# A change to a kernel

A Trainium2 kernel in Tile. Each change is traced through the code before it is run; then its result is given, and at the end why.

## The inputs

From the reference program:

~~~python
D_MODEL = 1024
BATCH = 1
SEQ = 1024
DEPTH = 2
GRID_W = 64
CTX_LEN = 256
N_MIXERS = 2
EPS = 1e-6
S5_GC = 16
S5_G = D_MODEL // S5_GC
S5_P = 64
MLA_H = 16
MLA_NOPE = 64
MLA_ROPE = 32
MLA_V = 64
MLA_QL = D_MODEL // 2
MLA_KVL = D_MODEL // 4
MLA_QK = MLA_NOPE + MLA_ROPE
ROPE_BASE = 10000.0
Q_BLOCK = 128
FFN_HIDDEN = ((8 * D_MODEL + 3 * 256 - 1) // (3 * 256)) * 256
kernel_name = 'hybrid_s5_mla_adaln_prefix_trunk'
_drawn_inputs = setup_inputs
def setup_inputs(seed: int = 0) -> dict:
    key = jax.random.key(seed)
    ks = iter(jax.random.split(key, 64))
    f32 = jnp.float32
    D = D_MODEL
    NA = (DEPTH + 1) // 2
    NB = DEPTH // 2
    def nrm(shape, scale):
        return jax.random.normal(next(ks), shape, f32) * scale
    n = jnp.arange(S5_P, dtype=f32)
    return {
        'x': nrm((BATCH, SEQ, D), 1.0),
        'c': nrm((BATCH, D), 1.0),
        'ctx': nrm((BATCH, CTX_LEN, D), 1.0),
        'c_ctx': nrm((D,), 1.0),
        'mod_w': nrm((DEPTH, D, 6 * D), 0.5 * D ** -0.5),
        'mod_b': nrm((DEPTH, 6 * D), 0.02),
        'norm_mix': 1.0 + nrm((DEPTH, D), 0.02),
        'norm_ffn': 1.0 + nrm((DEPTH, D), 0.02),
        'ffn_w_in': nrm((DEPTH, D, 2 * FFN_HIDDEN), D ** -0.5),
        'ffn_w_out': nrm((DEPTH, FFN_HIDDEN, D), FFN_HIDDEN ** -0.5),
        's5_w_in': nrm((NA, D, D), D ** -0.5),
        's5_A_re': -0.5 + nrm((NA, 2, S5_G, S5_P), 0.01),
        's5_A_im': math.pi * n + nrm((NA, 2, S5_G, S5_P), 0.01),
        's5_log_step': jax.random.uniform(next(ks), (NA, 2, S5_G), f32, math.log(1e-3), math.log(1e-1)),
        's5_B_re': nrm((NA, 2, S5_G, S5_P, S5_GC), (2 * S5_GC) ** -0.5),
        's5_B_im': nrm((NA, 2, S5_G, S5_P, S5_GC), (2 * S5_GC) ** -0.5),
        's5_C_re': nrm((NA, 2, S5_G, S5_GC, S5_P), S5_P ** -0.5),
        's5_C_im': nrm((NA, 2, S5_G, S5_GC, S5_P), S5_P ** -0.5),
        's5_D': nrm((NA, D), 1.0),
        's5_w_glu': nrm((NA, D, 2 * D), D ** -0.5),
        's5_w_out': nrm((NA, D, D), D ** -0.5),
        'mla_w_in': nrm((NB, D, MLA_QL + MLA_KVL + MLA_ROPE), D ** -0.5),
        'mla_q_a_norm': 1.0 + nrm((NB, MLA_QL), 0.02),
        'mla_kv_a_norm': 1.0 + nrm((NB, MLA_KVL), 0.02),
        'mla_w_q_b': nrm((NB, MLA_QL, MLA_H * MLA_QK), MLA_QL ** -0.5),
        'mla_w_kv_b': nrm((NB, MLA_KVL, MLA_H * (MLA_NOPE + MLA_V)), MLA_KVL ** -0.5),
        'mla_q_norm': 1.0 + nrm((NB, MLA_QK), 0.02),
        'mla_k_norm': 1.0 + nrm((NB, MLA_QK), 0.02),
        'mla_w_o': nrm((NB, MLA_H * MLA_V, D), (MLA_H * MLA_V) ** -0.5),
    }
def setup_inputs(seed=0):
    import zlib
    import numpy as np
    out = dict(_drawn_inputs(seed))
    spreads = {}
    factors = {'ctx': 7.948,
     'c_ctx': 3.31,
     'norm_mix': 8.0,
     'norm_ffn': 6.52,
     's5_A_re': 8.0,
     's5_A_im': 3.028,
     's5_log_step': 3.649,
     's5_B_re': 4.44,
     's5_B_im': 4.391,
     's5_C_re': 4.298,
     's5_C_im': 4.118,
     'mla_q_a_norm': 8.0,
     'mla_kv_a_norm': 8.0,
     'mla_w_q_b': 2.831,
     'mla_q_norm': 8.0,
     'mla_k_norm': 8.0}
    for name, (base, spread) in spreads.items():
        noise = np.random.default_rng([zlib.crc32(name.encode()), seed]).standard_normal(out[name].shape)
        drawn = base * np.exp(spread * noise) if base else spread * noise
        out[name] = __import__('jax').numpy.asarray(drawn.astype(out[name].dtype))
    for name, factor in factors.items():
        out[name] = (out[name] * factor).astype(out[name].dtype)
    return out
~~~

## The kernel

This version passes the check below. Parts that the changes do not touch are left out, as marked.

~~~python
import math
import numpy as np
import concourse.bass as bass
import concourse.tile as tile
from concourse import mybir
F32 = mybir.dt.float32
F32R = mybir.dt.float32r
I32 = mybir.dt.int32
AF = mybir.ActivationFunctionType
ALU = mybir.AluOpType
AX = mybir.AxisListType
PSUM = bass.MemoryType.PSUM
DRAM = bass.MemoryType.DRAM
D = 1024
SEQ = 1024
CTX = 256
TB = 8
JC = CTX // TB
JL = SEQ // TB
J = JC + JL
TOK = CTX + SEQ
HID = 2816
NH = HID // 128
G = 64
P = 64
C16 = 16
HEADS = 16
QK = 96
EPS = 1e-6
GRID_W = 64
ROPE = 32
ROPE_BASE = 10000.0
MAGIC = 12582912.0
TWO_PI_DOWN = 6.283185
# ... lines 35 to 38 left out
SCALE = QK ** -0.5
def _units(w):
    k, n = w.shape
    return np.ascontiguousarray(
        w.reshape(k // 128, 128, n // 128, 128).transpose(2, 1, 0, 3)).reshape(n // 128, 128, k)
def _swap_index():
    i = np.arange(ROPE).reshape(2, 2, ROPE // 4)
    return i[:, ::-1].reshape(-1)
def _rope_rows():
    half = ROPE // 2
    n = np.arange(SEQ)
    row = (n // GRID_W).astype(np.float32)
    col = (n % GRID_W).astype(np.float32)
    inv = np.float32(ROPE_BASE) ** (-np.arange(0, half, 2, dtype=np.float32) / np.float32(half))
    ang = np.stack([row[:, None] * inv, col[:, None] * inv], axis=1).astype(np.float32)
    cos, sin = np.cos(ang), np.sin(ang)
    c = np.stack([cos, cos], axis=2).reshape(SEQ, ROPE).T
    s = np.stack([-sin, sin], axis=2).reshape(SEQ, ROPE).T
    order = (8 * np.arange(JL)[None, :] + np.arange(TB)[:, None]).reshape(-1)
    return c[:, order].astype(np.float32), s[:, order].astype(np.float32)
# ... lines 59 to 114 left out
    def twice(u, v):
        return np.concatenate([u, v]).reshape(128, -1)
# ... lines 117 to 136 left out
    kv = a["mla_w_kv_b"][0].reshape(CTX, HEADS, 128)
# ... lines 138 to 150 left out
def trunk(tc, I, out, dbg=None):
# ... lines 152 to 155 left out
        def __init__(self, e):
            self.e = e
        def __getattr__(self, n):
            f = getattr(self.e, n)
            def call(*a, **k):
                r = f(*a, **k)
                if pinned:
                    tc.keep_in_program_order(r)
                return r
            return call
    V, S, Q, T, D_ = (Engine(e) for e in (nc.vector, nc.scalar, nc.gpsimd, nc.tensor, nc.sync))
    dma = D_.dma_start
    def mul(o, a, b, e=V):
        e.tensor_tensor(o, a, b, op=ALU.mult)
    def add(o, a, b, e=V):
        e.tensor_tensor(o, a, b, op=ALU.add)
    def sub(o, a, b, e=V):
        e.tensor_tensor(o, a, b, op=ALU.subtract)
    def ts(o, a, s1, s2, o0, o1, e=V):
        e.tensor_scalar(o, a, s1, s2, op0=o0, op1=o1)
    def copy(o, a):
        S.activation(o, a, AF.Copy)
    def split(h, l, x):
        S.activation(h, x, AF.Copy)
        V.tensor_tensor(l, x, h.bitcast(F32), op=ALU.subtract)
    def split_in(h, l, e):
        l32 = l.bitcast(F32)
        copy(h, l32)
        sub(l, l32, h.bitcast(F32), e)
    opened = []
    def pool(name, bufs=1, side="left", space=None):
        kw = {} if space is None else {"space": space}
        cm = tc.tile_pool(name=name, bufs=bufs, side=side, reuse_waits="tile", **kw)
        p = cm.__enter__()
        opened.append((p, cm))
        return p
    def close(*ps):
        for p in ps:
            i = [k for k, (q, _) in enumerate(opened) if q is p][0]
            opened.pop(i)[1].__exit__(None, None, None)
    def finish():
        for p in [q for q, _ in reversed(opened)]:
            close(p)
        dcm.__exit__(None, None, None)
    cp = pool("root")
    wp = pool("w", 3)
    dcm = tc.tile_pool(name="dr", bufs=1, space=DRAM)
    dp = dcm.__enter__()
    pp = None
    def psA():
        return pp.tile([128, 2, 512], F32, name="psA", tag="psA", bufs=2)
    def psB(n=4):
        return pp.tile([128, 512], F32, name="psB", tag="psB", bufs=n)
    def load_w(ap, n):
        raw = wp.tile([128, 1024], F32, name="wr", tag="wr")
        h = wp.tile([128, 1024], F32R, name="wh", tag="wh")
        l = wp.tile([128, 1024], F32R, name="wl", tag="wl")
        dma(raw[:, :n * 128], ap)
        split(h[:, :n * 128], l[:, :n * 128], raw[:, :n * 128])
        return h, l
    def weights(specs):
        raws = []
        def ahead(k):
            while len(raws) < min(k, len(specs)):
                ap, n = specs[len(raws)]
                raws.append(wp.tile([128, 1024], F32, name="wr", tag="wr"))
                dma(raws[-1][:, :n * 128], ap)
        def get(i=[0]):
            ahead(i[0] + 3)
            raw, n = raws[i[0]], specs[i[0]][1]
            i[0] += 1
            h = wp.tile([128, 1024], F32R, name="wh", tag="wh")
            l = wp.tile([128, 1024], F32R, name="wl", tag="wl")
            split(h[:, :n * 128], l[:, :n * 128], raw[:, :n * 128])
            return h, l
        ahead(2)
        return get
    def mm3(outs, w, xs, nk, ks=None):
        h, l = w
        for k in range(nk) if ks is None else ks:
            wk = slice(k * 128, k * 128 + 128)
            for i, (ww, part) in enumerate(((l, 0), (h, 1), (h, 0))):
                for n, o in enumerate(outs):
                    T.matmul(o, ww[:, wk], xs(k, n)[part],
                             start=(k == 0 and i == 0), stop=(k == nk - 1 and i == 2))
    def const(name, w, p=cp):
        t = p.tile([128, w], F32, name=name)
        dma(t, I[name])
        return t
    ident = const("ident", 128)
# ... lines 246 to 249 left out
    gm = const("gm", 9)
    rsel = const("rsel", 4)
    eps = cp.tile([128, 1], F32, name="eps")
    V.memset(eps, EPS)
    hpi = cp.tile([128, 1], F32, name="hpi")
    V.memset(hpi, math.pi / 2)
    magic = cp.tile([128, 1], F32, name="magic")
    V.memset(magic, MAGIC)
    modv = [cp.tile([128, 48, 2], F32, name=f"mod{l}") for l in range(2)]
    amul = cp.tile([128, 4, 8, 2], F32, name="amul")
    def mod_bias(l, i0, i1):
        add(modv[l][:, i0:i1, :], modv[l][:, i0:i1, :],
            modb[:, l * 48 + i0:l * 48 + i1, None].to_broadcast([128, i1 - i0, 2]))
    def mod_gain(l, half):
        i = (1 if half == 0 else 4) * 8
        n = 2 * l + half
        V.scalar_tensor_tensor(amul[:, n], modv[l][:, i:i + 8, :], 1.0,
                               gn[:, n * 8:n * 8 + 8, None].to_broadcast([128, 8, 2]),
                               op0=ALU.add, op1=ALU.mult)
    def mshift(l, half, ft, v):
        return modv[l][:, (0 if half == 0 else 24) + ft, v:v + 1]
    def mgate(l, half, ft, v):
        return modv[l][:, (16 if half == 0 else 40) + ft, v:v + 1]
    def square(o, x):
        S.activation(o, x, AF.Square)
    def rstd_of(p, acc, dim, ncol, nsub, pst, r=None):
        pt = pst()
        w = ncol // nsub
        for n in range(nsub):
            T.matmul(pt[:, n, :w], ones, acc[:, n * w:n * w + w], start=True, stop=True)
        if r is None:
            r = p.tile([128, 640], F32, name="rst", tag="nr", bufs=1)[:, :ncol]
        S.activation(acc.rearrange("p (n w) -> p n w", n=nsub), pt[:, :nsub, :w], AF.Sqrt,
                     bias=eps, scale=1.0 / dim)
        V.reciprocal(r, acc)
        return r
    def modnorm(p, xs, ncol, nsub, ranges, l, half, outs, pst, nb=3, spare=None):
        acc = spare[0] if spare else p.tile([128, ncol], F32, name="acc", tag="nacc", bufs=1)
        for f in range(8):
            if f == 0:
                square(acc, xs[0])
            else:
                sq = spare[f] if spare else p.tile([128, ncol], F32, name="sq", tag="ns", bufs=nb)
# ... lines 293 to 298 left out
        for ft in range(8):
            t = xs[ft] if spare else p.tile([128, ncol], F32, name="nt", tag="ns", bufs=nb)
# ... lines 301 to 306 left out
            yield
    def step(g, n=1):
        for _ in range(n):
            if g is not None:
                next(g, None)
    def mixed(t):
        return t.rearrange("p (t j) -> p t j", j=J)
    R0 = ((lambda t: mixed(t)[:, :, 0:JC], 1), (lambda t: mixed(t)[:, :, JC:J], 0))
    RL = ((lambda t: t, 0),)
    def hl_of(tiles, w):
        return lambda k, n: (tiles[k][:, 0, n * w:n * w + w], tiles[k][:, 1, n * w:n * w + w])
    ubd = [dp.tile([TB, C16, 8, J], F32, name=f"ub{f}") for f in range(8)]
    ybd = [dp.tile([128, TOK], F32, name=f"yb{f}") for f in range(8)]
    ktd = [dp.tile([4, 32, 240], F32, name=f"kd{f}") for f in range(16)]
    xld = dp.tile([128, 8, SEQ], F32, name="xld")
    qd = dp.tile([HEADS, 2, 128, 512], F32, name="qd")
    kd = dp.tile([HEADS, 128, TOK], F32, name="kdr")
    vd = dp.tile([HEADS, 128, 10, 64], F32, name="vd")
    rkd = dp.tile([8, 10, 2, 128], F32, name="rkd")
    rsd = dp.tile([HEADS, SEQ], F32, name="rsd")
    od = dp.tile([HEADS, 2, 128, 512], F32, name="od")
# ... lines 328 to 330 left out
    GD = 2 * G
    r8 = sl.tile([128, GD], F32, name="r8")
    f8 = sp.tile([128, GD], F32, name="f8")
    bp = [sp.tile([128, TB, GD], F32, name=n) for n in ("bpr", "bpi")]
    cpw = [sp.tile([128, TB, GD], F32, name=n) for n in ("cpr", "cpi")]
    bb1 = sp.tile([128, GD + 1, C16], F32, name="bb1")
    bb2 = sp.tile([128, GD, C16], F32, name="bb2")
    sg = const("sg", 3, sp)
    def frac(o, y, n):
        ts(n, y, MAGIC, MAGIC, ALU.add, ALU.subtract)
        sub(o, y, n)
    def trig(c, s, f, a, scale=TWO_PI_DOWN):
        S.activation(a, f, AF.Abs)
        S.activation(s, f, AF.Sin, scale=scale)
        S.activation(c, a, AF.Sin, scale=-TWO_PI_DOWN, bias=hpi)
    def mod_first(st):
        cT = st.tile([128, 8, 2], F32, name="cT")
        dma(cT.rearrange("p a b -> p (a b)"), I["cT"])
        S.activation(cT, cT, AF.Silu)
        m2 = st.tile([128, 512], F32, name="m2")
        Q.memset(m2, 0.0)
        pts = [psB() for _ in range(4)]
        for k in range(8):
            mw = st.tile([128, 2048], F32, name="mw", bufs=3)
# ... lines 355 to 360 left out
        pt = psB()
# ... lines 362 to 367 left out
    def discretise(st):
        W = GD
        def small(name, dt=F32):
            return st.tile([128, W], dt, name=name)
# ... lines 372 to 377 left out
        def tanh_exp(o, x):
            S.activation(t1, x, AF.Tanh, scale=0.5)
            ts(t2, t1, -1.0, 1.0, ALU.mult, ALU.add)
            V.reciprocal(t2, t2)
            ts(t1, t1, 1.0, 1.0, ALU.mult, ALU.add)
            mul(o, t1, t2)
# ... lines 384 to 403 left out
        pr = st.tile([128, 9, W], F32, name="pr")
        pi = st.tile([128, 9, W], F32, name="pi")
# ... lines 406 to 416 left out
        m1 = st.tile([128, 8, W], F32, name="m1")
        m3_ = st.tile([128, 8, W], F32, name="m3")
# ... lines 419 to 429 left out
        def by_d(t, d):
            return t.rearrange("p t (r d) -> p t r d", d=2)[:, :, :, d]
# ... lines 432 to 458 left out
        for g0 in range(0, GD, gh):
            b1 = st.tile([128, gh, C16], F32, name="b1")
            b2 = st.tile([128, gh, C16], F32, name="b2")
            tb = st.tile([128, gh, C16], F32, name="tb")
# ... lines 463 to 475 left out
    def load_x(p, c):
        x = p.tile([128, 8, 640], F32, name="xc", bufs=1)
        for f in range(0, 8, 2):
            dma(x[:, f:f + 2], I["xT"][:, f:f + 2, c * 640:c * 640 + 640])
        return x
    def w_in_norm(p, xc):
        acc = p.tile([128, 640], F32, name="acc", tag="nacc", bufs=1)
        square(acc, xc[:, 0])
        for f in range(1, 8):
            sq = p.tile([128, 640], F32, name="sq", tag="ns", bufs=3)
            square(sq, xc[:, f])
            add(acc, acc, sq, (V, Q)[f % 2])
        yield
        r = rstd_of(p, acc, D, 640, 2, psA)
        for f in range(8):
            mul(xc[:, f], xc[:, f], r, (V, Q)[f % 2])
        yield
    def w_in_mod(xc, f):
        t = xc[:, f]
        for view, v in R0:
            ts(view(t), view(t), amul[:, 0, f, v:v + 1], mshift(0, 0, f, v), ALU.mult, ALU.add)
    def w_in_split(xc, f):
        o = hp.tile([128, 2, 640], F32R, name="h")
        split(o[:, 0], o[:, 1], xc[:, f])
        return o
    def w_in_mm(c, h, beside):
        for m in range(8):
            w = load_w(I["swi"][m], 8)
            pt = psA()
            mm3([pt[:, 0, :320], pt[:, 1, :320]], w, hl_of(h, 320), 8)
            ut = hp.tile([128, 640], F32, name="ut", bufs=2)
            copy(ut.rearrange("p (n w) -> p n w", n=2), pt[:, :, :320])
            for t in range(4):
                dma(ubd[m][4 * c + t].rearrange("c g j -> g c j"), ut[:, t * J:t * J + J])
            beside(m)
# ... lines 511 to 525 left out
    def beside(m):
        step(g)
        if m == 3:
            for f in range(8):
                w_in_mod(x, f)
# ... lines 531 to 542 left out
    def load_c(q):
        c = ge.tile([128, 2, 8, C16], F32, name="cc", bufs=3)
        dma(c.rearrange("p a b c -> p a (b c)"), I["c12"][q])
        coef[q] = c
    def sign_c(q):
        c = coef[q]
        S.activation(c[:, 0], c[:, 0], AF.Copy, scale=sg[:, 1:2])
    sh = [128, 4, TB, C16]
    def stack_a(k):
        k0 = 4 * k
        c = coef[k // 2][:, :, 4 * (k % 2):4 * (k % 2) + 4]
        def pw(t):
            return t.rearrange("p t g -> p g t")[:, k0:k0 + 4, :, None].to_broadcast(sh)
        def cf(t):
            return t[:, :, None, :].to_broadcast(sh)
        def one(name, p_, x1, x2, op, e, p, nb):
            u = ge.tile(sh, F32, name="su", tag="su" + name, bufs=1)
            a = p.tile(sh, F32, name=name, tag=name, bufs=nb)
            mul(a, pw(p_[0]), cf(x1), e)
            mul(u, pw(p_[1]), cf(x2), e)
            e.tensor_tensor(a, a, u, op=op)
            return a.rearrange("p g t c -> p g (t c)")
        bs = one("sb", bp, bb1[:, k0:k0 + 4], bb2[:, k0:k0 + 4], ALU.add, Q, ge, 2)
        cs = one("sc", cpw, c[:, 0], c[:, 1], ALU.subtract, V, gp, 7)
        cw = gp.tile([128, 4, 128], F32, name="cw", bufs=7)
# ... lines 568 to 570 left out
    def stack_b(k):
# ... lines 572 to 576 left out
        pt = psB()
        for s in range(4):
            T.transpose(pt[:, s * 128:s * 128 + 128], bs[:, s], ident)
        bt = gp.tile([128, 4, 192], F32, name="bt", bufs=4)
# ... lines 581 to 586 left out
            def b2(d):
                kk = 4 * k + 2 * gi + d
                return bb1[:, kk:kk + 2, :].rearrange("p a b -> p (a b)")
# ... lines 590 to 596 left out
    def lag_out(q):
        kt = gp.tile([128, 240], F32, name="kt", bufs=1)
        copy(kt, pks.pop(q)[:, :240])
        V.scalar_tensor_tensor(kt[:, 112:128], dmask, dk[:, q:q + 1], kt[:, 112:128], op0=ALU.mult, op1=ALU.add)
        dma(ktd[q].rearrange("s c k -> (s c) k"), kt)
    def lag_in(q):
        mt = gp.tile([128, 4, 128], F32, name="mt", bufs=3)
        for t in range(TB):
            dma(mt[16 * t:16 * t + 16],
                ktd[q][:, 0:16, 16 * (7 - t):16 * (7 - t) + 128].rearrange("g c k -> c g k"))
        mts[q] = mt
    def load_u(ft):
        ug = gp.tile([128, 8, J], F32, name="ug")
        dma(ug, ubd[ft].rearrange("t c g j -> (t c) g j"))
        return ug
    ugs, gys, tab, tys = {}, {}, {}, {}
    NPC, NW, NGY = 2, 2, 2
    sh4 = [128, 4, J]
    def tables_a(n):
        ty = wp.tile([128, 1024], F32, name="ty", tag="wr")[:, :4 * J].rearrange("p (a b) -> p a b", a=4)
        tn = wp.tile([128, 1024], F32, name="tn", tag="wh")[:, :4 * J].rearrange("p (a b) -> p a b", a=4)
        for i in range(4):
            S.activation(ty[:, i], idx[:, (i % 2) * J:(i % 2) * J + J], AF.Copy, scale=f8[:, 4 * n + i:4 * n + i + 1])
        S.activation(tn, ty, AF.Identity, bias=magic)
        tys[n] = ty, tn
    def tables_b(n):
        ty, tn = tys[n]
        V.scalar_tensor_tensor(ty, tn, MAGIC, ty, op0=ALU.subtract, op1=ALU.subtract)
    def tables_c(n):
        ty, tn = tys.pop(n)
        tcs = gp.tile(sh4, F32, name="tcs", bufs=4)
        tsn = gp.tile(sh4, F32, name="tsn", bufs=4)
        trig(tcs, tsn, ty, tn, sg[:, 2:3])
        tab[n] = tcs, tsn
# ... lines 631 to 650 left out
    def in_products(n):
        bt, ug = stb[n][0], ugs[n // 4]
        va = []
        for sw in range(2):
            v = psA()
            for i in range(4):
                T.matmul(v[:, i // 2, (i % 2) * J:(i % 2) * J + J], bt[:, i, 64 * sw:64 * sw + 128],
                         ug[:, (2 * n + i // 2) % 8], start=True, stop=True)
            va.append(v)
        return va
    def in_turn(n, va):
        pq = []
        for v, t, nm in zip(va, tab[n], ("pc", "pq")):
            p_ = gt.tile(sh4, F32, name=nm, tag=nm, bufs=NPC)
            mul(p_.rearrange("p (g d) j -> p g (d j)", g=2), v[:, :, :2 * J],
                t.rearrange("p (g d) j -> p g (d j)", g=2))
            pq.append(p_)
        return pq
    def in_sum(pq):
        w = gt.tile([128, 4, J + 1], F32, name="ww", bufs=NW)
        add(w[:, :, :J], pq[0], pq[1], Q)
        copy(w[:, 1::2, J:J + 1], w[:, 1::2, 0:1])
        z = wp.tile([128, 1024], F32, name="zz", tag="wl")[:, :4 * J].rearrange("p (a b) -> p a b", a=4)
        Q.memset(z[:, 0::2, 0:1], 0.0)
        Q.memset(z[:, 1::2, JC - 1:JC], 0.0)
        return w, z
    def scans(n, w, z):
        def scan(o, x_, i, init):
            m_ = o.shape[-1]
            V.tensor_tensor_scan(o, r8[:, 4 * n + i:4 * n + i + 1].to_broadcast([128, m_]), x_,
                                 init, op0=ALU.mult, op1=ALU.add)
        for i in (1, 3):
            scan(z[:, i, 0:JC - 1][:, ::-1], w[:, i, 1:JC][:, ::-1], i, 0.0)
        for i in (0, 2):
            scan(z[:, i, 1:J], w[:, i, 0:J - 1], i, 0.0)
        for i in (1, 3):
            scan(z[:, i, JC:J][:, ::-1], w[:, i, JC + 1:J + 1][:, ::-1], i, z[:, i, 0:1])
    def turn_back(n, z):
        qc = gt.tile(sh4, F32, name="qc", bufs=2)
        qs = gt.tile(sh4, F32, name="qs", bufs=2)
        mul(qc, z, tab[n][0])
        mul(qs, z, tab[n][1])
        return qc, qs
    def out_products(n, rot):
        _, cs, cw = stb.pop(n)
        ug, mt = ugs[n // 4], mts[n // 2]
        py = psB()
        for gi in range(2):
            o = py[:, gi * J:gi * J + J]
            T.matmul(o, mt[:, (2 * n + gi) % 4], ug[:, (2 * n + gi) % 8], start=True, stop=False)
            for d in range(2):
                for i in range(2):
                    T.matmul(o, (cs, cw)[i][:, 2 * gi + d], rot[i][:, 2 * gi + d],
                             start=False, stop=d == 1 and i == 1)
        return py
    def out_copy(n, py):
        f = n // 4
        if n % 4 == 0:
            gys[f] = gt.tile([128, 8, J], F32, name="gy", bufs=NGY)
        gl = (2 * n) % 8
        copy(gys[f][:, gl:gl + 2], py[:, :2 * J].rearrange("p (g j) -> p g j", g=2))
    def store_y(f_):
        dst = ybd[f_].rearrange("(g c) (t j) -> t c g j", g=8, t=TB)
        for t in range(TB):
            dma(dst[t], gys[f_][16 * t:16 * t + 16])
# ... lines 716 to 764 left out
    def tA():
        return hA.tile([128, 2, 640], F32R, name="ha", tag="ha")
    def raw_y(c, ft):
        o = tA()
        dma(o[:, 1].bitcast(F32), ybd[ft][:, 640 * c:640 * c + 640])
        return o
# ... lines 771 to 775 left out
    x = xp.tile([128, 8, TOK], F32, name="x")
    hB = pool("hB", 9)
    s0 = pool("s0")
    sbc = s0.tile([128, 2, 1024], F32, name="sbc")
    def mod_row(l, i, vecs=(0, 1)):
        w = wp.tile([128, 1024], F32, name="wr", tag="wr")
        dma(w, I["mt0"][i - 16] if l == 0 else I["mt1"][i])
        for v in vecs:
            scr = s0.tile([128, 1024], F32, name="scr", tag="scr", bufs=1)
            V.scalar_tensor_tensor(scr, w, 1.0, sbc[:, v, :], op0=ALU.mult, op1=ALU.mult,
                                   accum_out=modv[l][:, i, v:v + 1])
    def tB():
        return hB.tile([128, 2, 640], F32R, name="hb", tag="hb")
    def norm0(p, c, l, half, h, new, spare=None):
        def outs(ft):
            h.append(new())
            return h[-1]
        return modnorm(p, [x[:, f, c * 640:c * 640 + 640] for f in range(8)], 640, 2, R0, l, half, outs, psA, 3, spare)
    def resid0(m, pv, c0, half):
        for n in range(2):
            for v, js in ((1, slice(0, JC)), (0, slice(JC, J))):
                xv = mixed(x[:, m, c0 + n * 320:c0 + n * 320 + 320])[:, :, js]
                V.scalar_tensor_tensor(xv, mixed(pv[:, n])[:, :, js], mgate(0, half, m, v), xv,
                                       op0=ALU.mult, op1=ALU.add)
    def halves(t):
        return t.rearrange("p (n w) -> p n w", n=2)
    def gelu_y(o):
        y = s0.tile([128, 640], F32, name="gy", tag="gy", bufs=2)
        S.activation(y, o[:, 1].bitcast(F32), AF.Gelu_apprx_tanh)
        split(o[:, 0], o[:, 1], y)
    def load_gy(c, out_):
        for ft in range(8):
            o = raw_y(c, ft)
            gelu_y(o)
            out_.append(o)
            yield
# ... lines 812 to 815 left out
    for c in range(2):
        av = []
        for m in range(8):
# ... lines 819 to 825 left out
            sg = s0.tile([128, 2, 320], F32, name="sg", tag="sg", bufs=2)
# ... lines 827 to 852 left out
        for m in range(8):
            wt = load_w(I["swo"][m], 8)
            pt = psA()
            mm3([pt[:, 0, :320], pt[:, 1, :320]], wt, hl_of(av, 320), 8)
            step(bg, rate)
            resid0(m, pt[:, :, :320], c * 640, 0)
    if dbg.get("stop") == 2:
        dma(dbg["x"], x)
        return finish()
    GROUPS = (5, 5, 6, 6)
    def ffn(p, new, l, h, nsub, w, resid_to, pst, extra=lambda i: None, bg=None):
        def hidden(i):
            pts = []
            for m in (i, NH + i):
                wt = load_w(I[f"fi{l}"][m], 8)
                pt = pst()
                mm3([pt[:, n, :w] for n in range(nsub)], wt, hl_of(h, w), 8)
                pts.append(pt[:, :nsub, :w])
            sg = p.tile([128, nsub, w], F32, name="sg", tag="sg", bufs=2)
            S.activation(sg, pts[0], AF.Silu)
            mul(sg, pts[1], sg)
            o = new()
            split(o[:, 0].rearrange("p (n w) -> p n w", n=nsub),
                  o[:, 1].rearrange("p (n w) -> p n w", n=nsub), sg)
            extra(i)
            return o
        def project(i0, tiles):
            n_ = len(tiles)
            last = i0 + n_ == NH
            for m in range(8):
                wt = load_w(I[f"fo{l}"][m][:, i0 * 128:(i0 + n_) * 128], n_)
                pt = pst()
                mm3([pt[:, n, :w] for n in range(nsub)], wt, hl_of(tiles, w), n_)
                if last:
                    step(bg)
                resid_to(m, pt[:, :nsub, :w], last)
        i0 = 0
        pend = None
        for gsz in GROUPS:
# ... lines 892 to 894 left out
            for i in range(1, gsz):
                tiles.append(hidden(i0 + i))
                if i0 + gsz == NH:
                    step(bg)
            pend = (i0, tiles)
            i0 += gsz
        project(*pend)
        step(bg, 13)
    h1, h2, h3 = [], [], []
    def extra0(i):
        mod_row(1, i, (0, 1) if i < 16 else (0,))
        if i == 15:
            mod_bias(1, 0, 16)
            mod_gain(1, 0)
    def extra1(i):
        for k in (22 + 2 * i, 23 + 2 * i):
            if k < 48:
                mod_row(1, k, (0,))
        if i == 13:
            add(modv[1][:, 16:48, 0], modv[1][:, 16:48, 0], modb[:, 64:96])
            V.scalar_tensor_tensor(amul[:, 3, :, 0], modv[1][:, 32:40, 0], 1.0, gn[:, 24:32],
                                   op0=ALU.add, op1=ALU.mult)
    def resid_ffn0(c):
        def f(m, pv, last):
            resid0(m, pv, c * 640, 1)
            if last and c == 1:
                dma(xld[:, m].rearrange("p (t j) -> p t j", t=TB), mixed(x[:, m])[:, :, JC:J])
        return f
    ffn(s0, tB, 0, h, 2, 320, resid_ffn0(0), psA, extra0, norm0(s0, 1, 0, 1, h1, tA))
    ffn(s0, tB, 0, h1, 2, 320, resid_ffn0(1), psA, extra1, norm0(s0, 0, 1, 0, h2, tA))
    close(s0, hB)
    if dbg.get("stop") == 3:
        dma(dbg["x"], x)
        return finish()
    scq = cp.tile([128, HEADS, 8], F32, name="scq")
    nsc = cp.tile([128, HEADS, 8], F32, name="nsc")
    qa = [pool("qa0"), None]
    krot = qa[0].tile([128, TOK], F32, name="krot")
    pess = qa[0].tile([128, 10], F32, name="pess")
    ckn, qan = [], []
    def low_tiles(c):
        ckn.append(qa[c].tile([128, 2, 2, 640], F32R, name="ckn"))
        qan.append([qa[c].tile([128, 2, 512], F32R, name=f"qan{k}") for k in range(4)])
    def tM():
        return hm.tile([128, 2, 640], F32R, name="hm")
    low_tiles(0)
    NS = 2
    hm = pool("hm", 8)
    m1 = pool("m1")
    ppe = psB()
    def lat(t):
        return mixed(t)[:, :, JC:J]
    def low_rank(raws, acc, dim, ncol, nsub, g0, pst):
        r = rstd_of(qa[0], acc, dim, ncol, nsub, pst)
        for i, t in enumerate(raws):
            V.scalar_tensor_tensor(acc, t[:, 1].bitcast(F32), gm[:, g0 + i:g0 + i + 1], r,
                                   op0=ALU.mult, op1=ALU.mult)
            copy(t[:, 0], acc)
            sub(t[:, 1], acc, t[:, 0].bitcast(F32), Q)
    def part(c, h, bg, late):
        tk = m1.tile([128, 640], F32, name="tk", bufs=1)
        dma(tk, I["tk"][:, c * 640:c * 640 + 640])
        acc, raws = None, []
        for m in (4, 5, 6, 0, 1, 2, 3):
            wt = load_w(I["wi"][m], 8)
            if m >= 4:
                pt = psA()
                mm3([pt[:, 0, :320], pt[:, 1, :320]], wt, hl_of(h, 320), 8)
                pv, ncol = pt[:, :, :320], 640
            else:
                pt = psB()
                pv = pt.rearrange("p (t j) -> p t j", t=4)
                mm3([pv], wt, lambda k, n: (lat(h[k][:, 0]), lat(h[k][:, 1])), 8)
                pv, ncol = pt, 512
            if late is not None:
                late()
                late = None
            if m == 6:
                sq = m1.tile([128, 640], F32, name="sq", tag="ns", bufs=NS)
                square(halves(sq), pv)
                pk = m1.tile([128, 640], F32, name="pk", tag="ns", bufs=NS)
                V.scalar_tensor_tensor(halves(pk), pv, gm[:, 2:3], halves(tk), op0=ALU.mult, op1=ALU.mult)
                def late(sq=sq, pk=pk, raws=raws, acc=acc):
                    low_rank(raws, acc, 256, 640, 2, 7, psA)
                    for i in range(5):
                        T.matmul(ppe[:, 5 * c + i:5 * c + i + 1], sq[:, i * 128:i * 128 + 128], rsel[:, 3:4],
                                 start=True, stop=True)
                    p2 = psA()
                    for n in range(2):
                        T.matmul(p2[:, n, :320], sel[:, 0:128], pk[:, n * 320:n * 320 + 320], start=True, stop=True)
                    copy(halves(krot[:, c * 640:c * 640 + 640]), p2[:, :, :320])
            else:
                raw = m1.tile([128, 640], F32, name="raw", tag="ns", bufs=NS)[:, :ncol]
                raws.append(ckn[c][:, m - 4] if m >= 4 else qan[c][m])
                rv = halves(raw) if m >= 4 else raw
                copy(rv, pv)
                dma(raws[-1][:, 1].bitcast(F32), raw)
                if m in (4, 0):
                    acc = qa[0].tile([128, 640], F32, name="acc", tag="lacc", bufs=1)[:, :ncol]
                    square(acc, raw)
                else:
                    sq = m1.tile([128, 640], F32, name="sq", tag="ns", bufs=NS)[:, :ncol]
                    square(sq, raw)
                    add(acc, acc, sq, Q)
            if m == 6:
                raws = []
            step(bg, 2)
        return lambda: low_rank(raws, acc, 512, 512, 1, 3, lambda: psB().rearrange("p (n w) -> p n w", n=1))
    late = part(0, h2, norm0(m1, 1, 1, 0, h3, tM, [x[:, f, 0:640] for f in range(8)]), None)
    close(xp, hA)
    kq = pool("kq", 2, "right")
    qa[1] = pool("qa1", 1, "right")
    low_tiles(1)
    late = part(1, h3, None, late)
    close(m1, hm)
    mp = pool("m2")
    tq = const("tq", SEQ, mp)
    kraw = {}
    behind = []
    def later(f):
        if behind:
            behind.pop()()
        if f:
            behind.append(f)
    def newton(r, v, t):
        S.activation(r, v, AF.Sqrt)
        V.reciprocal(r, r)
        mul(t, r, r)
        mul(t, t, v)
        ts(t, t, -0.5, 1.5, ALU.mult, ALU.add)
        mul(r, r, t)
    def big():
        return mp.tile([128, 2560], F32, name="big", tag="big", bufs=2)
    def queries_out(hd, hf, w):
        cs_ = slice(hf * 512, hf * 512 + 512)
        pt = psB()
        mm3([pt], w, lambda k, n: (qan[hf][k][:, 0], qan[hf][k][:, 1]), 4)
        sq = mp.tile([128, 512], F32, name="sq", tag="sq", bufs=3)
        square(sq, pt)
        qf = mp.tile([128, 512], F32, name="qf", bufs=3)
        V.scalar_tensor_tensor(qf, pt, gm[:, 0:1], tq[:, cs_], op0=ALU.mult, op1=ALU.mult)
        dma(qd[hd, hf], qf)
        def small():
            pss = psB()
            for b in range(4):
                T.matmul(pss[:, b:b + 1], sq[:, b * 128:b * 128 + 128], rsel[:, 0:1], start=True, stop=True)
            V.tensor_copy(scq[:, hd, 4 * hf:4 * hf + 4], pss[:, 0:4])
        later(small)
    def keys_in(hp_):
        wt = next_w()
        kr = mp.tile([128, TOK], F32, name="kraw", bufs=4)
        kss = mp.tile([128, 10, 2], F32, name="kss", bufs=3)
        kraw[hp_] = kr, kss
        for c in range(2):
            pt = psA()
            mm3([pt[:, 0, :320], pt[:, 1, :320]], wt,
                lambda k, n: (ckn[c][:, k, 0, n * 320:n * 320 + 320], ckn[c][:, k, 1, n * 320:n * 320 + 320]), 2)
            kc = kr[:, c * 640:c * 640 + 640]
            copy(halves(kc), pt[:, :, :320])
            sq = mp.tile([128, 640], F32, name="sk", tag="sk", bufs=2)
            mul(sq, kc, kc, (Q, V)[c])
            def small(c=c, sq=sq):
                pss = psB()
                for i in range(5):
                    T.matmul(pss[:, 2 * i:2 * i + 2], sq[:, i * 128:i * 128 + 128], rsel[:, 1:3], start=True, stop=True)
                add(kss[:, 5 * c:5 * c + 5], pss[:, :10].rearrange("p (a b) -> p a b", b=2),
                    pess[:, 5 * c:5 * c + 5, None].to_broadcast([128, 5, 2]))
            later(small)
    def values_out(hg):
        wt = next_w()
        vt = big().rearrange("p (h a d) -> p h a d", h=4, a=10)
        for i in range(0, 10, 2):
            pt = psB()
            for n in range(2):
                o = pt[:, n * 256:n * 256 + 256]
                b = (i + n) % 5
                ii = slice(b * 128, b * 128 + 128)
                for k in range(2):
                    ch, cl = (ckn[(i + n) // 5][:, k, j, ii] for j in range(2))
# ... lines 1074 to 1083 left out
    def keys_scale(hp_):
        kss = kraw[hp_][1]
        ts(kss, kss, 1.0 / QK, EPS, ALU.mult, ALU.add)
        kr_ = mp.tile([128, 10, 2], F32, name="kr_", bufs=2)
        kt_ = mp.tile([128, 10, 2], F32, name="kt_", bufs=2)
        newton(kr_, kss, kt_)
        pt = psB()
        T.transpose(pt[0:20, 0:128], kr_.rearrange("p a b -> p (a b)"), ident)
        rt = mp.tile([20, 128], F32, name="rt", bufs=2)
        copy(rt, pt[0:20, 0:128])
        dma(rkd[hp_].rearrange("a h p -> (a h) p"), rt)
        bt = big()
        for half in range(2):
            src = rkd[hp_][:, half]
            bc = bass.AP(tensor=src.tensor, offset=src.offset, ap=[[0, 64]] + [list(a) for a in src.ap])
            dma(bt[64 * half:64 * half + 64, TOK:].rearrange("p (a b) -> p a b", a=10), bc)
        kraw[hp_] += (bt,)
    def keys_out(hp_):
        raw, _, bt = kraw.pop(hp_)
        kn, kr = bt[:, 0:TOK], bt[:, TOK:]
        V.scalar_tensor_tensor(kn, raw, gm[:, 1:2], kr, op0=ALU.mult, op1=ALU.mult)
        mul(kr, krot, kr, Q)
        for half in range(2):
            for lo, t in ((0, kn), (64, kr)):
                dma(kd[2 * hp_ + half, lo:lo + 64], t[64 * half:64 * half + 64])
    def queries_scale(h0, h1):
        v = scq[:, h0:h1]
        ts(v, v, 1.0 / QK, EPS, ALU.mult, ALU.add)
        t = mp.tile([128, h1 - h0, 8], F32, name=f"sct{h0}")
        r = mp.tile([128, h1 - h0, 8], F32, name=f"scr{h0}")
        newton(r, v, t)
        ts(v, r, SCALE, 0.0, ALU.mult, ALU.add)
        ts(nsc[:, h0:h1], r, -SCALE, 0.0, ALU.mult, ALU.add)
    seq = []
    nq, nv = iter(range(1, HEADS)), iter(range(4))
    def seq_q():
        h_ = next(nq, None)
        if h_ is not None:
            seq.extend([("q", h_, 0), ("q", h_, 1)])
    for i in range(8):
        seq.append(("k", i))
        if i == 0:
            seq.append(("q", 0, 1))
        seq_q()
        seq.append(("s", i))
        if i % 2 == 0:
            seq.append(("v", next(nv)))
        else:
            seq_q()
        if i:
            seq.append(("o", i - 1))
    seq.append(("o", 7))
    for _ in range(HEADS):
        seq_q()
    wsrc = {"q": ("wq", 4), "k": ("wk", 2), "v": ("wv", 4)}
    next_w = weights([(I["wq"][0], 4)] + [(I[wsrc[t[0]][0]][t[1]], wsrc[t[0]][1]) for t in seq
                                          if t[0] in "kv" or t[0] == "q" and t[2] == 0])
    w0 = next_w()
    queries_out(0, 0, w0)
    late()
    V.tensor_copy(pess, ppe[:, :10])
    for t in seq:
        if t[0] == "q":
            if t[2] == 0:
                w0 = next_w()
            queries_out(t[1], t[2], w0)
            if t[1:] == (13, 1):
                queries_scale(0, 13)
        elif t[0] == "k":
            keys_in(t[1])
        elif t[0] == "v":
            values_out(t[1])
        elif t[0] == "s":
            keys_scale(t[1])
        else:
            keys_out(t[1])
    later(None)
    queries_scale(13, 16)
    close(mp, *qa)
    close(pp)
    pp = pool("ps2", 2, space=PSUM)
    hA = pool("hA1", 8, "right")
    at = pool("at")
    rs2 = at.tile([128, HEADS, 2, 2, 4], F32, name="rs2")
    kv = {}
    def tA1():
        return hA.tile([128, 2, 512], F32R, name="ha", tag="ha")
    def load_kv(hd):
        kt = kq.tile([128, 2, TOK], F32R, name="kt")
        dma(kt[:, 1].bitcast(F32), kd[hd])
        vt = kq.tile([128, 10, 128], F32R, name="vt")
        vr = kq.tile([128, 10, 64], F32, name="vr", bufs=1)
        dma(vr, vd[hd])
        kv[hd] = kt, vt, vr
    def split_k(hd, i):
        kt = kv[hd][0][:, :, i * 640:i * 640 + 640]
        split_in(kt[:, 0], kt[:, 1], Q)
    def split_v(hd):
        _, vt, vr = kv[hd]
        V.tensor_copy(vt[:, :, 0:64], vr)
        sub(vt[:, :, 64:128], vr, vt[:, :, 0:64].bitcast(F32), Q)
    units = [(hd, hf) for hd in range(HEADS) for hf in range(2)]
    qts = {}
    def load_q(n):
        qt = kq.tile([128, 2, 512], F32R, name="qt")
        dma(qt[:, 1].bitcast(F32), qd[units[n][0], units[n][1]])
        qts[n] = qt
    def split_q(n):
        split_in(qts[n][:, 0], qts[n][:, 1], V)
    open_s = []
    def scores_a(n, b):
        hd, hf = units[n]
        kt, qt = kv[hd][0], qts[n]
        pa = pp.tile([128, 2, 512], F32, name="psS", tag="psS", bufs=2)
        qs = slice(b * 128, b * 128 + 128)
        for j, (qp_, kp_) in enumerate(((1, 0), (0, 1), (0, 0))):
            for o, c0 in ((pa[:, 0], 0), (pa[:, 1], 512)):
                T.matmul(o, qt[:, qp_, qs], kt[:, kp_, c0:c0 + 512], start=j == 0, stop=j == 2)
        flat = pa.rearrange("p a b -> p (a b)")
        mx = at.tile([128, 3], F32, name="mx", bufs=4)
        V.reduce_max(mx[:, 0:1], flat, axis=AX.X)
        open_s.append((n, b, flat, mx))
    def scores_b():
        n, b, flat, mx = open_s.pop()
        hd, hf = units[n]
        kt, qt = kv[hd][0], qts[n]
        i = 4 * hf + b
        pb = pp.tile([128, 256], F32, name="psE", tag="psE", bufs=1)
        qs = slice(b * 128, b * 128 + 128)
        for j, (qp_, kp_) in enumerate(((1, 0), (0, 1), (0, 0))):
            T.matmul(pb, qt[:, qp_, qs], kt[:, kp_, 1024:], start=j == 0, stop=j == 2)
        V.reduce_max(mx[:, 1:2], pb, axis=AX.X)
        V.scalar_tensor_tensor(mx[:, 2:3], mx[:, 0:1], mx[:, 1:2], nsc[:, hd, i:i + 1], op0=ALU.max, op1=ALU.mult)
        sc = scq[:, hd, i:i + 1]
        p = at.tile([128, TOK], F32, name="p", bufs=8)
        S.activation(p[:, 1024:], pb, AF.Exp, bias=mx[:, 2:3], scale=sc, accum_out=rs2[:, hd, hf, 1, b:b + 1])
        S.activation(p[:, :1024], flat, AF.Exp, bias=mx[:, 2:3], scale=sc, accum_out=rs2[:, hd, hf, 0, b:b + 1])
        return p
    def key_tile(ps, k):
        tp = pp.tile([128, 512], F32, name="psT", tag="psT", bufs=2)
        for b in range(4):
            T.transpose(tp[:, b * 128:b * 128 + 128], ps[b][:, k * 128:k * 128 + 128], ident)
        ph_ = at.tile([128, 512], F32R, name="ph", bufs=6)
        pl_ = at.tile([128, 512], F32R, name="pl", bufs=6)
# ... lines 1228 to 1230 left out
        else:
            pf = at.tile([128, 512], F32, name="pf", bufs=3)
# ... lines 1233 to 1237 left out
    def row_sums(n):
        hd, hf = units[n]
        r4 = at.tile([128, 4], F32, name="r4", bufs=2)
        add(r4, rs2[:, hd, hf, 0], rs2[:, hd, hf, 1])
        V.reciprocal(r4, r4)
        pt = pp.tile([128, 512], F32, name="psT", tag="psT", bufs=2)
        T.transpose(pt[0:4, 0:128], r4, ident)
        rt = at.tile([4, 128], F32, name="rt", bufs=2)
        V.tensor_copy(rt, pt[0:4, 0:128])
        dst = rsd[hd:hd + 1, hf * 512:hf * 512 + 512]
        dma(dst.rearrange("a (b p) -> (a b) p", b=4), rt)
        rb = wp.tile([128, 1024], F32, name="rb", tag="wr")
        dma(rb[:, 0:512], dst.to_broadcast([128, 512]))
        rbs[n] = rb
    def pv(n, k, hl_, po=[None]):
        hd, hf = units[n]
        if k == 0:
            po[0] = pp.tile([128, 512], F32, name="psO", tag="psO", bufs=1)
        for part in range(2):
            T.matmul(po[0], kv[hd][1][:, k], hl_[part], start=k == 0 and part == 0, stop=k == 9 and part == 1)
        if k == 9:
            ot = rbs[n][:, 512:]
            mul(ot, po[0], rbs[n][:, 0:512])
            dma(od[hd, hf], ot)
    def heads_in(p, f, c, o, nb=1):
        oa = p.tile([128, 512], F32, name="oa", bufs=nb)
        ob = p.tile([128, 512], F32, name="ob", bufs=nb)
        for hh in range(2):
            dma(oa[64 * hh:64 * hh + 64], od[2 * f + hh, c, 0:64])
            dma(ob[64 * hh:64 * hh + 64], od[2 * f + hh, c, 64:128])
        add(oa, oa, ob, Q)
        copy(o[:, 0], oa)
        sub(o[:, 1], oa, o[:, 0].bitcast(F32), Q)
    NU = len(units)
    LAG = 5
    SCORES_AT = (0, 2, 4, 6)
    DIRECT = (1, 4, 6, 9)
# ... lines 1275 to 1284 left out
    for b in range(4):
        scores_a(0, b)
        cur.append(scores_b())
    row_sums(0)
    pend = []
    for n in range(NU):
        hd, hf = units[n]
# ... lines 1292 to 1325 left out
    x = xp.tile([128, 8, SEQ], F32, name="xl")
    def psN():
        return psB(8).rearrange("p (n w) -> p n w", n=1)
    def tB1():
        return hB.tile([128, 2, 512], F32R, name="hb", tag="hb")
    def norm1(c, h):
        def outs(ft):
            h.append(tA1())
            return h[-1]
        return modnorm(s1, [x[:, f, c * 512:c * 512 + 512] for f in range(8)], 512, 1, RL, 1, 1, outs, psN)
    def resid1(half, c):
        cs_ = slice(c * 512, c * 512 + 512)
        def f(m, pv_, last):
            V.scalar_tensor_tensor(x[:, m, cs_], pv_[:, 0], mgate(1, half, m, 0), x[:, m, cs_],
                                   op0=ALU.mult, op1=ALU.add)
            if half == 1 and last:
                dma(out[:, m, cs_], x[:, m, cs_])
        return f
    next_w = weights([(I["wo"][m], 8) for m in range(8)] * 2)
    def second():
        for f in range(8):
            ot1.append(tB1())
            heads_in(s1, f, 1, ot1[f], 2)
            yield
    h, h1, ot1 = [], [], []
    for c, (ot, bg, rate) in enumerate(((ot0, second(), 1), (ot1, norm1(0, h), 2))):
# ... lines 1352 to 1362 left out
    ffn(s1, tB1, 1, h, 1, 512, resid1(1, 0), psN, bg=norm1(1, h1))
    ffn(s1, tB1, 1, h1, 1, 512, resid1(1, 1), psN)
    finish()
def kernel(**inputs):
# ... lines 1367 to 1371 left out
    I = {n[3:]: nc.dram_tensor(n, v.shape, mybir.dt.from_np(v.dtype), kind="ExternalInput").ap()
         for n, v in arrays.items()}
    out = nc.dram_tensor("out", (128, 8, SEQ), F32, kind="ExternalOutput").ap()
# ... lines 1375 to 1381 left out
~~~

## The check

Each version is built for the chip and then run in the instruction-level simulator with its race detector on. The run must end, and the outputs must be finite and agree with the reference within bounds. A version can fail by a data race, a semaphore race, a deadlock, NaN or inf, wrong values, a read of memory that it has not written, or a refusal by the build. The simulator fills memory that was never written with NaN and refuses most reads of bytes that still belong to an earlier tile. Tile gives a tile its slot at its first write; tiles of one tag take their slots in the order in which the code first writes them, while other ready work may be reordered; a deadlock over slots is found when the kernel is built. The race detector takes semaphore waits and drains, with what follows from them, as order. Queue order serves between TensorE's matmuls and transposes, except in the row-tile case below; on another engine it does not order a compute instruction's write after an earlier compute instruction's read, whatever the distance. It also counts as data races, when nothing orders them, two engines on one PSUM bank and 32-partition quadrant, reads included; two matmuls from different row tiles of one tiling mode into one bank and quadrant; and two Pool instructions in which different Q7 cores both read or both write the same 16 partitions, the cores being counted from each operand's start partition. A wait on an engine's compute instruction covers its earlier compute instructions. Most reads of SBUF or PSUM bytes last written under another tensor's name are refused, padding included.

## Change 1, to the kernel above

~~~diff
--- before.py
+++ after.py
@@ -926,8 +926,8 @@
     if dbg.get("stop") == 3:
         dma(dbg["x"], x)
         return finish()
-    scq = cp.tile([128, HEADS, 8], F32, name="scq")
-    nsc = cp.tile([128, HEADS, 8], F32, name="nsc")
+    scq = cp.tile([128, 8, HEADS], F32, name="scq")
+    nsc = cp.tile([128, 8, HEADS], F32, name="nsc")
     qa = [pool("qa0"), None]
     krot = qa[0].tile([128, TOK], F32, name="krot")
     pess = qa[0].tile([128, 10], F32, name="pess")
@@ -998,7 +998,7 @@
                     add(acc, acc, sq, Q)
             if m == 6:
                 raws = []
-            step(bg, 2)
+            step(bg, 5 if m in (4, 5) else 2)
         return lambda: low_rank(raws, acc, 512, 512, 1, 3, lambda: psB().rearrange("p (n w) -> p n w", n=1))
     late = part(0, h2, norm0(m1, 1, 1, 0, h3, tM, [x[:, f, 0:640] for f in range(8)]), None)
     close(xp, hA)
@@ -1025,20 +1025,29 @@
         mul(r, r, t)
     def big():
         return mp.tile([128, 2560], F32, name="big", tag="big", bufs=2)
-    def queries_out(hd, hf, w):
-        cs_ = slice(hf * 512, hf * 512 + 512)
-        pt = psB()
-        mm3([pt], w, lambda k, n: (qan[hf][k][:, 0], qan[hf][k][:, 1]), 4)
-        sq = mp.tile([128, 512], F32, name="sq", tag="sq", bufs=3)
+    qsel = mp.tile([128, 31], F32R, name="qsel")
+    qs0 = mp.tile([128, 31], F32, name="qs0")
+    V.memset(qs0, 0.0)
+    V.tensor_copy(qs0[:, 15:16], rsel[:, 0:1])
+    V.tensor_copy(qsel, qs0)
+    qacc = []
+    def queries_out(hd, w, first, last):
+        pt = psA()
+        mm3([pt[:, 0], pt[:, 1]], w, lambda k, n: (qan[n][k][:, 0], qan[n][k][:, 1]), 4)
+        sq = wp.tile([128, 2, 512], F32, name="sq", tag="wr")
         square(sq, pt)
-        qf = mp.tile([128, 512], F32, name="qf", bufs=3)
-        V.scalar_tensor_tensor(qf, pt, gm[:, 0:1], tq[:, cs_], op0=ALU.mult, op1=ALU.mult)
-        dma(qd[hd, hf], qf)
+        qf = mp.tile([128, 2, 512], F32, name="qf", bufs=2)
+        V.scalar_tensor_tensor(qf, pt, gm[:, 0:1], tq.rearrange("p (n w) -> p n w", n=2), op0=ALU.mult, op1=ALU.mult)
+        dma(qd[hd].rearrange("n p w -> p n w"), qf)
+        sh_ = [wp.tile([128, 2, 512], F32R, name="sq" + t, tag="w" + t) for t in "hl"]
+        split(sh_[0], sh_[1], sq)
         def small():
-            pss = psB()
-            for b in range(4):
-                T.matmul(pss[:, b:b + 1], sq[:, b * 128:b * 128 + 128], rsel[:, 0:1], start=True, stop=True)
-            V.tensor_copy(scq[:, hd, 4 * hf:4 * hf + 4], pss[:, 0:4])
+            if first:
+                qacc[:] = [psB(), psB()]
+            for n in range(2):
+                for i in range(2):
+                    T.matmul(qacc[n][0:16], qsel[:, 15 - hd:31 - hd], sh_[i][:, n],
+                             start=first and i == 0, stop=last and i == 1)
         later(small)
     def keys_in(hp_):
         wt = next_w()
@@ -1107,28 +1116,33 @@
             for lo, t in ((0, kn), (64, kr)):
                 dma(kd[2 * hp_ + half, lo:lo + 64], t[64 * half:64 * half + 64])
     def queries_scale(h0, h1):
-        v = scq[:, h0:h1]
-        ts(v, v, 1.0 / QK, EPS, ALU.mult, ALU.add)
-        t = mp.tile([128, h1 - h0, 8], F32, name=f"sct{h0}")
-        r = mp.tile([128, h1 - h0, 8], F32, name=f"scr{h0}")
+        qss = mp.tile([16, 2, 512], F32, name="qss", bufs=1)
+        for n in range(2):
+            V.tensor_copy(qss[:, n], qacc[n][0:16])
+        pt = psB()
+        for i in range(8):
+            T.transpose(pt[:, 16 * i:16 * i + 16], qss[:, i // 4, 128 * (i % 4):128 * (i % 4) + 128], ident[0:16, 0:16])
+        v = scq[:, :, h0:h1]
+        ts(v, pt[:, :128].rearrange("p (i h) -> p i h", h=16)[:, :, h0:h1], 1.0 / QK, EPS, ALU.mult, ALU.add)
+        t = mp.tile([128, 8, h1 - h0], F32, name=f"sct{h0}")
+        r = mp.tile([128, 8, h1 - h0], F32, name=f"scr{h0}")
         newton(r, v, t)
         ts(v, r, SCALE, 0.0, ALU.mult, ALU.add)
-        ts(nsc[:, h0:h1], r, -SCALE, 0.0, ALU.mult, ALU.add)
+        ts(nsc[:, :, h0:h1], r, -SCALE, 0.0, ALU.mult, ALU.add)
     seq = []
-    nq, nv = iter(range(1, HEADS)), iter(range(4))
+    nq, nv = iter(range(HEADS)), iter(range(4))
     def seq_q():
         h_ = next(nq, None)
         if h_ is not None:
-            seq.extend([("q", h_, 0), ("q", h_, 1)])
+            seq.append(("q", h_))
     for i in range(8):
         seq.append(("k", i))
-        if i == 0:
-            seq.append(("q", 0, 1))
-        seq_q()
+        if i > 1:
+            seq_q()
         seq.append(("s", i))
         if i % 2 == 0:
             seq.append(("v", next(nv)))
-        else:
+        if i > 1:
             seq_q()
         if i:
             seq.append(("o", i - 1))
@@ -1136,18 +1150,12 @@
     for _ in range(HEADS):
         seq_q()
     wsrc = {"q": ("wq", 4), "k": ("wk", 2), "v": ("wv", 4)}
-    next_w = weights([(I["wq"][0], 4)] + [(I[wsrc[t[0]][0]][t[1]], wsrc[t[0]][1]) for t in seq
-                                          if t[0] in "kv" or t[0] == "q" and t[2] == 0])
-    w0 = next_w()
-    queries_out(0, 0, w0)
-    late()
+    next_w = weights([(I[wsrc[t[0]][0]][t[1]], wsrc[t[0]][1]) for t in seq if t[0] in "kvq"])
     V.tensor_copy(pess, ppe[:, :10])
-    for t in seq:
+    for n, t in enumerate(seq):
         if t[0] == "q":
-            if t[2] == 0:
-                w0 = next_w()
-            queries_out(t[1], t[2], w0)
-            if t[1:] == (13, 1):
+            queries_out(t[1], next_w(), t[1] in (0, 13), t[1] in (12, 15))
+            if t[1] == 13:
                 queries_scale(0, 13)
         elif t[0] == "k":
             keys_in(t[1])
@@ -1157,6 +1165,8 @@
             keys_scale(t[1])
         else:
             keys_out(t[1])
+        if n == 0:
+            late()
     later(None)
     queries_scale(13, 16)
     close(mp, *qa)
@@ -1213,8 +1223,8 @@
         for j, (qp_, kp_) in enumerate(((1, 0), (0, 1), (0, 0))):
             T.matmul(pb, qt[:, qp_, qs], kt[:, kp_, 1024:], start=j == 0, stop=j == 2)
         V.reduce_max(mx[:, 1:2], pb, axis=AX.X)
-        V.scalar_tensor_tensor(mx[:, 2:3], mx[:, 0:1], mx[:, 1:2], nsc[:, hd, i:i + 1], op0=ALU.max, op1=ALU.mult)
-        sc = scq[:, hd, i:i + 1]
+        V.scalar_tensor_tensor(mx[:, 2:3], mx[:, 0:1], mx[:, 1:2], nsc[:, i, hd:hd + 1], op0=ALU.max, op1=ALU.mult)
+        sc = scq[:, i, hd:hd + 1]
         p = at.tile([128, TOK], F32, name="p", bufs=8)
         S.activation(p[:, 1024:], pb, AF.Exp, bias=mx[:, 2:3], scale=sc, accum_out=rs2[:, hd, hf, 1, b:b + 1])
         S.activation(p[:, :1024], flat, AF.Exp, bias=mx[:, 2:3], scale=sc, accum_out=rs2[:, hd, hf, 0, b:b + 1])
~~~

### Trace

1. The hunks in order:
 - `scq`, `nsc` become `[128, 8, HEADS]`, the same 512 bytes each.
 - `part` steps its background generator 5 times at m = 4 and 5.
 - `qsel` (F32R) and `qs0`, 31 columns each, are new in `mp`. `queries_out` handles both halves at once: PSUM tag psA, `sq` in tag wr, its split in tags wh/wl, sums into `qacc` (two psB tiles).
 - `queries_scale` copies `qacc` rows 0:16, transposes eight blocks into a psB tile, then scales into `scq`/`nsc`.
 - `seq` holds one entry per query head, and none while i is 0 or 1.
 - Weight specs are one per k, v, q entry; the early `queries_out(0, 0, w0)` goes; `late()` runs after entry 0.
 - `scores_b` indexes `[:, i, hd:hd + 1]`.

2. Layout of the scales. `v = scq[:, :, h0:h1]` puts block i = 4*half + b and head in the same order that `scores_b` reads, `nsc[:, i, hd:hd + 1]`. The transposes put block i at columns 16*i to 16*i+15, and the view `"p (i h) -> p i h", h=16` matches. The layout question closes here.

3. The selector. `qs0` is zero except column 15. The slice `15 - hd:31 - hd` is 15:31 for head 0, 8:24 for head 7 and 0:16 for head 15. Column 15 falls at position hd in each, so head hd fills row hd. Both tiles are written before any matmul, and the slices stay within 31 columns. The contents of `rsel` come from `_constants`, which is left out.

4. Accumulation in `qacc`. Does a group survive thirteen heads? Each half has its own one-bank psB tile, and `start=first and i == 0` is set only for heads 0 and 13. The Trainium skill's PSUM page says a matmul with first_mm clears bits over the whole bank and the quadrants written; no other group writes those two banks while they are held. Zero columns write the other rows, so all 16 rows read by `queries_scale` are defined. This closes.

5. Deferral of the query sums. `later(f)` runs the pending function and then stores f. `queries_out(13, ...)` therefore runs head 12's `small`, with stop set, before `queries_scale(0, 13)` reads `qacc`. Head 13's `small` is still pending, so `qacc[:]` is not yet replaced. At the end `later(None)` runs head 15's. Query order closes.

6. Slots. psB has 4: two held by `qacc` leave two for the short-lived tiles, and `ppe` is last read by `V.tensor_copy(pess, ppe[:, :10])` before the first `qacc`. For wr, `get` looks ahead to three raws; the current raw is freed by its split before `sq` needs a slot, and `sq` is freed by its own split. For wh/wl, one weight pair, one pending `sq` pair and the next weight pair make 3, and the earlier weight's last matmul precedes the next `sq` split. No cycle appears in the printed lines. `mp` trades 12288 bytes of `sq` and `qf` for 8192 of `qf` plus the 4096-byte `qss` and 248 bytes of selector, little growth.

7. Position of `late()`. It is `part(1)`'s returned lambda, which normalises `qan[1]`. It now runs after `keys_in(0)`, which reads only `ckn`. The first `queries_out` comes later, so `qan` is ready. `ppe` is complete because both parts' inner `late` ran at m = 0. This closes.

8. The sequence by hand:
 - i = 0: `("k", 0)`, `("s", 0)`, `("v", 0)`.
 - i = 1: `("k", 1)`, `("s", 1)`, `("o", 0)`.
 - i = 2: `("k", 2)`, `("q", 0)`, `("s", 2)`, `("v", 1)`, `("q", 1)`, `("o", 1)`.
 - i = 7: `("k", 7)`, `("q", 10)`, `("s", 7)`, `("q", 11)`, `("o", 6)`.
 Then `("o", 7)` and heads 12 to 15. Before the change at least one query entry stood between every k and s.

9. Does anything depend on that query entry? `keys_in` writes `kss` only in its deferred `small`: `add(kss[:, 5 * c:5 * c + 5], pss[:, :10]..., pess...)`. In `keys_in(0)`, c = 0 ends with `later(small)` and `behind` holds c = 0. At c = 1, `later(small)` runs c = 0, which writes `kss[:, 0:5]`, and stores c = 1. On return `kss[:, 5:10]` has no writer issued.

10. What could run c = 1 before entry `("s", 0)`? After n = 0 comes `late()`, which is `low_rank`: `rstd_of`, vector and scalar instructions, no `later`. Next is `keys_scale(0)`, whose first instruction is `ts(kss, kss, 1.0 / QK, EPS, ALU.mult, ALU.add)` over all [128, 10, 2]. It does not call `later` either. `values_out` is partly left out, but it comes after `("s", 0)` and cannot help. Thus 10 of the 20 columns are read with no earlier write.

11. Could scheduling repair this? The dependency is recorded in code order: the read by `ts` is traced before the write by c = 1's `add`, so that add becomes a later write that must follow the read. The slot, given at c = 0's write, holds in columns 5:10 either never-written bytes or those of a tile from a closed pool. For i = 1 the same gap stands between `("k", 1)` and `("s", 1)`. From i = 2 on, the query entry runs the pending sum, and those trips are right.

12. Remaining place: `step(bg, 5 if m in (4, 5) else 2)` moves `norm0`'s work earlier within `part(0)`; its outputs are `tM` tiles, first consumed in `part(1)`. The body of `modnorm` is partly left out, and nothing printed makes this a fault.

13. The fault met first, and on every schedule, is `keys_scale(0)` reading `kss[:, 5:10]` before its deferred sum has been issued. NaN or wrong key scales would only follow from that read. The forecast is a read of memory not written for this tile.

Verdict before the run: it reads memory that it has not written, or goes out of bounds (chance of passing: 3 in 100).

### Result

The version read memory that it had not written, or went out of bounds.

~~~text
RuntimeError: Attempt to read data for sbuf tensor kss_16971 (id: 1893) accessed memory that's potentially conflicting with
  - hm_16319 (line 939, 
~~~

## Trying a fix

Steps 9 to 11 found it: `kss_16971` is the key-sum tile, and the conflicting `hm_16319` (line cut after 939) is its bytes' earlier owner. `later(None)` must precede `keys_scale` where no query entry intervenes, trips 0 and 1; later trips need no change.

~~~diff
--- before.py
+++ after.py
@@ -1163,4 +1163,6 @@
             values_out(t[1])
         elif t[0] == "s":
+            if t[1] < 2:
+                later(None)
             keys_scale(t[1])
         else:
~~~

`later(None)` issues the pending c = 1 sum, so all ten blocks of `kss` are written before `ts` reads them, in trips 0 and 1. No query sum is pending there, so `qacc` is untouched and no tile or byte is added. One psB tile is taken a little earlier, with neither `qacc` tile yet held. What remains is a fault hidden behind the first, in the `qacc` sums or the F32R selector's rounding; their printed lines look sound. Chance of passing: 86 in 100.

The patched version passed the check.

The run confirms that with the c = 1 sum issued before `keys_scale` in trips 0 and 1 the whole program passes in the simulator; the patched version was not run on a chip. The patch cures the fault and keeps all of the change. It gives up the deferral of that sum past a later entry in those two trips. A work entry that drains the sum, placed in `seq` between k and s, would serve too.

## Why change 1 failed

A write handed to `later` is issued only when `later` is called again, so a reader of its result must stand after such a call; Tile cannot order a read after a write that the code issues later. The rule comes from the code and the check's refusal of stale bytes. Before the change a query entry in every trip made that call.

A chip would be harmed (not run): the code scales the keys in the second 640 columns of pairs 0 and 1 by values made from stale bytes instead of their sums.

The trace in hindsight. The forecast was right and for the right cause. Steps 8 to 11 decided it: listing `seq` by hand, then asking who runs the c = 1 sum. The counts hold on recount: 10 of 20 columns, heads 10 and 11 at i = 7, 12288 against 8192 + 4096 + 248 bytes.

Step 10's list is incomplete: "`rstd_of`, vector and scalar instructions" leaves out the Pool subtraction `sub(t[:, 1], acc, t[:, 0].bitcast(F32), Q)` in `low_rank`. Its point, no call of `later`, stands. Step 7's "reads only `ckn`" is too narrow: the c = 0 sum that `keys_in(0)` issues also reads `pess`, but `pess` is written before the loop, so the step's conclusion stands.

The result settles step 11's alternative: the bytes were those of a closed pool's tile. Steps 3 and 12 left `rsel`'s contents and `modnorm`'s body open; the patched version keeps both and passes in the simulator.

To carry over. When a change reorders or thins a work list whose entries defer writes through a one-deep queue such as `later`, check for every trip, above all the first ones, that some call drains the pending write before its result is read.
